# A change to a kernel

A Trainium2 kernel in Tile. Each change is traced through the code before it is run; then its result is given, and at the end why.

## The inputs

From the reference program:

~~~python
D_MODEL = 2048
BATCH = 1
SEQ = 512
DEPTH = 1
CHUNK = 64
HEAD_DIM = 128
N_HEADS_SB = 8
N_HEADS_FOX = 8
W_SB = N_HEADS_SB * HEAD_DIM
W_FOX = N_HEADS_FOX * HEAD_DIM
MIX_WIDTH = W_SB + W_FOX
IN_COLS = 3 * W_SB + 3 * W_FOX + N_HEADS_FOX
D_FF = 4 * D_MODEL
Q_BLOCK = 128
EPS = 1e-6
kernel_name = "hybrid_stickbreaking_fox_block"
_drawn_inputs = setup_inputs
def setup_inputs(seed: int = 0) -> dict:
    key = jax.random.key(seed)
    ks = jax.random.split(key, 12)
    f32 = jnp.float32
    x = jax.random.normal(ks[0], (BATCH, SEQ, D_MODEL), f32)
    g_attn = 1.0 + 0.05 * jax.random.normal(ks[1], (DEPTH, D_MODEL), f32)
    w_in = jax.random.normal(ks[2], (DEPTH, D_MODEL, IN_COLS), f32) * D_MODEL ** -0.5
    b_f = jax.random.uniform(ks[3], (DEPTH, N_HEADS_FOX), f32, 1.0, 4.0)
    g_out_sb = 1.0 + 0.05 * jax.random.normal(ks[4], (DEPTH, W_SB), f32)
    g_out_fox = 1.0 + 0.05 * jax.random.normal(ks[5], (DEPTH, W_FOX), f32)
    w_out = jax.random.normal(ks[6], (DEPTH, MIX_WIDTH, D_MODEL), f32) * MIX_WIDTH ** -0.5
    g_mlp = 1.0 + 0.05 * jax.random.normal(ks[7], (DEPTH, D_MODEL), f32)
    w_up = jax.random.normal(ks[8], (DEPTH, D_MODEL, D_FF), f32) * D_MODEL ** -0.5
    w_down = jax.random.normal(ks[9], (DEPTH, D_FF, D_MODEL), f32) * D_FF ** -0.5
    g_final = 1.0 + 0.05 * jax.random.normal(ks[10], (D_MODEL,), f32)
    return {"x": x, "g_attn": g_attn, "w_in": w_in, "b_f": b_f,
            "g_out_sb": g_out_sb, "g_out_fox": g_out_fox, "w_out": w_out,
            "g_mlp": g_mlp, "w_up": w_up, "w_down": w_down, "g_final": g_final}
def setup_inputs(seed=0):
    import zlib
    import numpy as np
    out = dict(_drawn_inputs(seed))
    spreads = {}
    factors = {}
    for name, (base, spread) in spreads.items():
        noise = np.random.default_rng([zlib.crc32(name.encode()), seed]).standard_normal(out[name].shape)
        drawn = base * np.exp(spread * noise) if base else spread * noise
        out[name] = __import__('jax').numpy.asarray(drawn.astype(out[name].dtype))
    for name, factor in factors.items():
        out[name] = (out[name] * factor).astype(out[name].dtype)
    return out
~~~

## The kernel

This version passes the check below. Parts that the changes do not touch are left out, as marked.

~~~python
from contextlib import ExitStack
import concourse.bass as bass
import concourse.tile as tile
from concourse import mybir
from concourse._compat import with_exitstack
from concourse.masks import make_identity
F32 = mybir.dt.float32
F32R = mybir.dt.float32r
AF = mybir.ActivationFunctionType
ALU = mybir.AluOpType
PSUM = bass.MemoryType.PSUM
P = 128
NT = 512
TB = NT // P
D = 2048
KC = D // P
NH = 8
# ... lines 18 to 21 left out
WSB = NH * P
O1 = 6 * WSB
NU = DFF // P // 2
NV = 3 * P
# ... lines 26 to 28 left out
def block_kernel(ctx, tc, x, g_attn, w_in, b_f, g_out_sb, g_out_fox, w_out, g_mlp, w_up, w_down, g_final, y):
    nc = tc.nc
    pe, act, dve, pool, sp = nc.tensor, nc.scalar, nc.vector, nc.gpsimd, nc.sync
    x = x[0]
    y = y[0]
    w_in, w_out, w_up, w_down = w_in[0], w_out[0], w_up[0], w_down[0]
    cp = ctx.enter_context(tc.tile_pool(name="const", bufs=1))
    wp = ctx.enter_context(tc.tile_pool(name="w", bufs=3))
# ... lines 37 to 41 left out
    lows, last_heads = [None], [None] * 5
    def split(hi, lo, src, scale=None):
        if scale is None:
            ins = act.copy(hi, src)
            lows[0] = dve.tensor_tensor(lo, src, hi.bitcast(F32), op=ALU.subtract)
        else:
            ins = act.mul(hi, src, scale)
# ... lines 49 to 51 left out
    def hi_lo(n):
# ... lines 53 to 56 left out
        return [wp.tile([P, 2 * NT], F32R, tag=f"w{c}", name=f"w{c}")[:, :n] for c in "hl"]
# ... lines 58 to 61 left out
    def rsqrt(out, v, a, b):
        act.activation(a, v, AF.Ln)
        act.activation(a, a, AF.Exp, scale=-0.5)
        dve.scalar_tensor_tensor(b, a, -0.5, v, op0=ALU.mult, op1=ALU.mult)
        dve.tensor_tensor(b, b, a, op=ALU.mult)
        dve.scalar_tensor_tensor(out, b, 1.5, a, op0=ALU.add, op1=ALU.mult)
    def row_rstd(ss, name):
        v = cp.tile([P, TB], F32, name=name + "v")
        dve.tensor_reduce(v, ss, axis=mybir.AxisListType.X, op=ALU.add)
        dve.tensor_scalar(v, v, 1.0 / D, EPS, op0=ALU.mult, op1=ALU.add)
# ... lines 72 to 101 left out
    form1 = ctx.enter_context(tc.tile_pool(name="form1", bufs=1, reuse_waits="tile"))
    h4 = [[form1.tile([P, 4, NT], F32R, tag=EARLY[2 * i + j], name=f"h{c}{i}") for j, c in enumerate("HL")] for i in range(KC // 4)]
# ... lines 104 to 107 left out
    K8 = KC // 2
    def v_columns(h):
        return 2 * WSB + h * P if h < NH else o0 + 2 * WSB + (h - NH) * P
    class Plan:
        def __init__(self):
            self.jobs = []
        def at(self, t, f, *args):
            self.jobs.append((t, len(self.jobs), f, args))
        def run(self):
            for _, _, f, args in sorted(self.jobs, key=lambda j: j[:2]):
                f(*args)
    class Piece:
        def __init__(self, src, a, b):
            self.src, self.a, self.b = src, a, b
        def load(self):
            self.raw = wp.tile([P, self.a, self.b], F32, tag="wraw", name="wraw")
            sp.dma_start(self.raw, self.src)
        def source(self):
            return self.raw
        def cast(self):
            self.hi, self.lo = (w.rearrange("p (a b) -> p a b", a=self.a) for w in hi_lo(self.a * self.b))
            act.copy(self.hi, self.source())
        def low(self):
            lows[0] = dve.tensor_tensor(self.lo, self.source(), self.hi.bitcast(F32), op=ALU.subtract)
        def plan(self, plan, load, cast, low):
            plan.at(load, self.load)
            plan.at(cast, self.cast)
            plan.at(low, self.low)
            return self
    def q_piece(i, which, half):
        h = order[i]
        c0 = (o0 if h >= NH else 0) + h % NH * P + which * WSB
        return Piece(w_in[half * K8 * P:(half + 1) * K8 * P, c0:c0 + P].rearrange("(a p) c -> p a c", p=P), K8, P)
    manual = tc.manual_schedule(engines={pe.engine, act.engine, dve.engine, sp.engine})
    manual.__enter__()
    acc_cms = [tc.tile_pool(name="acca", bufs=2, space=PSUM, reuse_waits="tile")]
    accs = [acc_cms[0].__enter__()]
    acc_turn = [0]
    class acc:
        @staticmethod
        def tile(*args, **kwargs):
            acc_turn[0] += 1
            return accs[1 - acc_turn[0] % 2].tile(*args, **kwargs)
    ps_of = {}
    def project(i, which, piece, half, k0, k1):
        if half == 0 and k0 == 0:
            ps_of[i, which] = acc.tile([P, NT], F32, tag="acc", name="accq")
        for a in range(k0, k1):
            k = half * K8 + a
            mm3(ps_of[i, which], piece.hi[:, a, :], piece.lo[:, a, :], hH[k], hL[k], k == 0, k == KC - 1)
    gp_cm = tc.tile_pool(name="gp", bufs=1, reuse_waits="tile")
# ... lines 159 to 164 stand in the diff
        vq = [stage.enter_context(tc.tile_pool(name="vq0", bufs=1, side="right", reuse_waits="tile"))]
        vps = [stage.enter_context(tc.tile_pool(name=f"v{c}", bufs=1, space=PSUM, reuse_waits="tile")) for c in "xyz"]
        HALVES = slice(0, 4), slice(4, 8)
        x1 = vf.tile([P, 2, K8, 2 * P], F32, tag="e0", name="x1")
        x11, x21 = x1[:, 0], x1[:, 1]
        x12, f5 = (vf.tile([P, K8, 2 * P], F32, tag=f"e{i}", name=name) for i, name in ((1, "x12"), (2, "f5")))
        def bank(c):
            return vps["xyz".index(c)].tile([P, 2, NT], F32, tag=c, name=f"v{c}")
        def vtile(i):
            return vq[min(i, 1)].tile([P, K8, NV], F32, tag=f"q{i}", name=f"q{i}")
        def stored(i):
            return vq[0].tile([P, 2, NV], F32, tag=f"s{i}", name=f"s{i}")
        vrows = w_in.rearrange("(s a p) c -> s p a c", s=2, p=P)
# ... lines 178 to 180 left out
        plan = Plan()
# ... lines 182 to 184 left out
        def load_x(k, n):
            i = k % 4
            sp.dma_start(x_block(k)[:, :, i * P:(i + n) * P], xq[:, :, k * P:(k + n) * P])
# ... lines 188 to 198 left out
        def x_low(k):
            dve.scalar_tensor_tensor(hL[k], turned[k], g_in[:, k:k + 1], hH[k].bitcast(F32), op0=ALU.mult, op1=ALU.subtract)
        def x_more(k):
            dve.tensor_scalar(x1[:, :, k, :], turned[k].rearrange("p (s n) -> p s n", s=2), g_in[:, k:k + 1], None, op0=ALU.mult)
        def x_right(k):
            act.mul(x12[:, k - K8, :], turned[k][:, :2 * P], g_in[:, k:k + 1])
        def x_sum(k):
            dve.scalar_tensor_tensor(f5[:, k - K8, :], turned[k][:, 2 * P:], g_in[:, k:k + 1], x21[:, k - K8, :], op0=ALU.mult, op1=ALU.add)
# ... lines 207 to 211 left out
        w_rows = w_in.rearrange("(s a p) c -> a p s c", s=2, p=P)
        c0, m = v_columns(order[0]), 2 * P + NH
        w_of = {}
        idle_ps = bank("x")
        still = wp.tile([P, 2 * NT], F32R, tag="wh", name="still")[:, :2 * P]
# ... lines 217 to 220 left out
        def keep_busy(n):
            for _ in range(n):
                pe.matmul(idle_ps[:, 0, :2 * P], still[:, :P], still, start=True, stop=True)
        def first_part(j, piece, i, part):
            for t in range(TB):
                ts = slice(t * P, (t + 1) * P)
                a, b = (hH[j], piece.hi) if part == "hh" else (hH[j], piece.lo) if part == "hl" else (hL[j], piece.hi)
                pe.matmul(first_ps[t][:, :m], a[:, ts], b[:, i, :], start=j == 0 and part == "hh", stop=False, skip_group_check=True)
        def first_values(j, piece, i, half):
            for t in (2 * half, 2 * half + 1):
# ... lines 231 to 253 stand in the diff
                 9: ((-2.59, turn_x), (-1.9, "cast"), (-1.85, x_high), (-1.6, x_right), (-1.5, "low"), (-1.4, x_low), (-1.3, x_sum))}
        for j, jobs in early.items():
            for dt, f in jobs:
                if isinstance(f, str):
                    plan.at(mm_at[j] + dt, getattr(pieces[j][0], f))
                else:
                    plan.at(mm_at[j] + dt, f, j)
        for k in range(2, K8):
            t, j = mm_at[k], k + K8
            for jj, dt in ((k, 0.0), (j, step)):
                for half in range(2):
                    plan.at(t + dt + 0.74 * half, first_values, jj, *pieces[jj], half)
            w = pieces[k][0]
            cast, low = (-2.4, -1.4) if k == 2 else (-5.36, -3.91)
# ... lines 268 to 275 stand in the diff
        plan.at(-55, columns, g_in, g_rows, KC)
        for i in range(TB + 1):
            plan.at(mm_at[2 + i] + 0.8, square_x, i // TB, i % TB, idle_ps)
        quads = {1: {}, 2: {}}
        early_11 = []
        def load_rows_of(t_, group, name, a, b=None):
            s, j = int(name[0]) - 1, int(name[1]) - 1
            c0 = v_columns(order[2 if group == 1 else 8]) + j * NV
            b = a if b is None else b
            sp.dma_start(t_[:, b:b + 2], vrows[s][:, a:a + 2, c0:c0 + NV])
        def load_quadrant(group, name, i, rows=range(0, K8, 2)):
# ... lines 287 to 290 left out
        def load_early():
            for half in range(2):
                early_11.append(vf.tile([P, 4, NV], F32, tag=f"e{5 + half}", name="early"))
# ... lines 294 to 297 left out
        TV = mm_at[KC - 1] + step - 0.2
        rows_ = xr.tile([KC + 2 * NH, P], F32, name="rows")
        def load_rows():
            i = 0
            for r in (g[0].rearrange("(h p) -> h p", p=P) for g in (g_mlp, g_out_sb, g_out_fox)):
                sp.dma_start(rows_[i:i + r.shape[0], :], r)
                i += r.shape[0]
            sp.dma_start(bf, b_f.to_broadcast([P, NH]))
        def take_rows():
            columns(g_rest, rows_, KC + 2 * NH)
            dve.tensor_scalar(g_rest[:, KC:], g_rest[:, KC:], -0.5 / P, None, op0=ALU.mult)
        plan.at(mm_at[5] + 0.5, load_rows)
        plan.at(TV + 3.05, take_rows)
        def sums_of_x(p, a):
            out, u, v = {7: (x21, x11, x21), 6: (x11, f5, x11)}[p]
            dve.tensor_tensor(out[:, a], u[:, a], v[:, a], op=ALU.subtract)
# ... lines 314 to 320 left out
        def copy_first(i, ps):
            if i == 0:
                first_v[0] = wp.tile([P, TB, 2 * P], F32, tag="wraw", name="v0")
            act.copy(first_v[0][:, 2 * i:2 * i + 2], ps[:, :, :2 * P])
            act.copy(gates[:, 2 * i:2 * i + 2], ps[:, :, 2 * P:m])
            if i == 1:
                sp.dma_start(vd[0], first_v[0])
        plan.at(TV + 5.1, copy_first, 0, Y)
        plan.at(TV + 7.8, copy_first, 1, Z)
        class Product(Piece):
            def __init__(self, p, group, a, T, first):
                self.p, self.a0, self.T, self.group = p, a, T, group
                self.a, self.b, self.first = 2, NV, first
                self.names = {1: ("11",), 2: ("21",), 3: ("22",), 5: ("11", "12", "11"), 6: ("11", "22", "11"),
                              4: ("21", "21", "11"), 7: ("12", "22", "12")}[p]
# ... lines 336 to 339 left out
            def sum(self):
                out, u, v = (quads[self.group][n][:, self.a0:self.a0 + 4] for n in self.names)
                dve.tensor_tensor(out, u, v, op=ALU.subtract)
            def left(self, k):
                p = self.p
                if p in (1, 2, 4):
                    i, j = {1: (0, 0), 2: (1, 0), 4: (1, 1)}[p]
                    return [h[k + i * K8][:, j * 2 * P:(j + 1) * 2 * P] for h in (hH, hL)]
                return [h[:, k, :] for h in S[p]]
            def multiply(self):
                ps = self.T[0]
                for t in range(2):
                    ts = slice(t * P, (t + 1) * P)
                    for i in range(2):
                        k = self.a0 + i
                        lh, ll = self.left(k)
                        mm3(ps[:, t, :NV], lh[:, ts], ll[:, ts], self.hi[:, i, :], self.lo[:, i, :],
                            self.first and k == 0, k == K8 - 1)
# ... lines 358 to 362 left out
        STARTS[2] = {p: END + i * TP for i, p in enumerate((2, 1, 5, 6, 4, 7, 3))}
# ... lines 364 to 487 left out
        def third():
            return wp.tile([P, 2, NV], F32, tag="wraw", name="s2")
        def open_quads():
            xr_cm.__exit__(None, None, None)
            vq.append(stage.enter_context(tc.tile_pool(name="vq1", bufs=1, side="right", reuse_waits="tile")))
# ... lines 493 to 497 left out
        for group in (1, 2):
# ... lines 499 to 501 left out
            T = {c: [None] for c in "xyz"}
# ... lines 503 to 522 left out
        for piece, load, cast, low in zip(first_pieces, (5.9, 6.0, END + 6 * TP), (21.1, 35.0, END + 7 * TP - 3.5), (22.55, 37.15, END + 7 * TP - 1.5)):
# ... lines 524 to 534 left out
    acc_cms.append(tc.tile_pool(name="accb", bufs=2, space=PSUM, reuse_waits="tile"))
# ... lines 536 to 541 left out
    with tc.tile_pool(name="att", bufs=1, side="right", reuse_waits="tile") as at, \
            tc.tile_pool(name="attp", bufs=1, space=PSUM, reuse_waits="tile") as atp:
# ... lines 544 to 549 left out
        plan = Plan()
# ... lines 551 to 601 left out
        class Head:
            def __init__(self, i):
                self.i, self.h = i, order[i]
# ... lines 605 to 632 left out
            def plan_fox(self, plan, t):
                h = self.h - NH
                def load():
                    self.cb = at.tile([P, NT], F32, tag="ul5", name="cb")
                    sp.dma_start(self.cb, ckd[h:h + 1, :].to_broadcast([P, NT]))
# ... lines 638 to 651 left out
                def scale():
                    dve.reciprocal(self.l, self.l)
                    for i, r in enumerate(rows(self.w)):
                        dve.tensor_scalar(r, r, self.l[:, i:i + 1], None, op0=ALU.mult)
                for dt, f in ((-4.0, load), (10.85, start), (14.6, maxed), (16.8, soft), (20.1, scale)):
# ... lines 657 to 671 left out
            def p_low(self):
                dve.tensor_tensor(self.pl, self.pt[:, :1280], self.ph.bitcast(F32), op=ALU.subtract)
# ... lines 674 to 700 left out
            def square_low(self):
                dve.tensor_tensor(self.sl, self.sq, self.sh.bitcast(F32), op=ALU.subtract)
# ... lines 703 to 710 left out
            def norm_2(self):
                gv = g_sb[:, self.h:self.h + 1] if self.h < NH else g_fx[:, self.h - NH:self.h - NH + 1]
                sq, va, ra = self.sq, self.va, self.ra
                dve.scalar_tensor_tensor(sq, self.q, P * EPS, ra, op0=ALU.add, op1=ALU.mult)
                dve.tensor_tensor(sq, sq, ra, op=ALU.mult)
                dve.scalar_tensor_tensor(va, sq, -3.0 * P, ra, op0=ALU.add, op1=ALU.mult)
                dve.scalar_tensor_tensor(mixed[:, self.h, :], self.os, gv, va, op0=ALU.mult, op1=ALU.mult)
        class WeightSums:
            def __init__(self, m, ds, place):
                self.m, self.ds, self.place, self.n = m, ds, place, len(ds) * NT
            def load(self, sides=(0, 1)):
                if 0 in sides:
                    self.b = self.place()
                    self.q = [self.b[:, i] for i in range(4)]
                for s in sides:
                    src = w_out[(2 * self.m + s) * P:(2 * self.m + s + 1) * P].rearrange("p (j c) -> p j c", j=2)
                    sp.dma_start(self.b[:, 2 * s:2 * s + 2], src[:, :, self.ds[0] * NT:self.ds[0] * NT + self.n])
            def high(self, i):
                self.both = at.tile([P, 2, NT], F32R, tag="thi", name="tboth")
                act.copy(self.both[:, 0], self.q[(0, 2)[i]][:, :NT])
            def low(self, i):
                dve.tensor_tensor(self.both[:, 1], self.q[(0, 2)[i]][:, :NT], self.both[:, 0].bitcast(F32), op=ALU.subtract)
                sp.dma_start(wraws[i][:, self.m // 2, :, self.m % 2], self.both.bitcast(F32))
            def sum(self, i):
                out, u, v = ((0, 1, 0), (1, 3, 1), (3, 3, 0), (2, 2, 3))[i]
                dve.tensor_tensor(self.q[out], self.q[u], self.q[v], op=ALU.subtract)
            def high_6(self):
                self.hi = at.tile([P, 2, NT], F32R, tag="thi", name="thi")[:, 0]
                act.copy(self.hi, self.q[3][:, :NT])
            def low_6(self):
                t2 = self.q[3][:, :NT]
                dve.tensor_tensor(t2.bitcast(F32R), t2, self.hi.bitcast(F32), op=ALU.subtract)
                sp.dma_start(whigh[:, self.m // 2, self.m % 2], self.hi.bitcast(F32))
            def store(self, q0=0, q1=4):
                sp.dma_start(wsums[:, self.m // 2, q0:q1, self.ds[0]:self.ds[0] + len(self.ds), self.m % 2],
# ... lines 746 to 769 stand in the diff
                at_ = (23.7, 24.4, 25.1, TPER + 2.4) if n > 8 else [TPER + dt for dt in (2.4, 3.1, 6.4, 7.1)]
                jobs += [(dt, lambda j=j: w.sum(j)) for j, dt in enumerate(at_)] + [(at_[-1] + 0.1, w.store)]
            for dt, f in jobs:
                plan.at(t + dt, f)
        def last_values(pieces, step, t):
            if step == 0 and t == 0:
                banks = [accs[1].tile([P, NT], F32, tag="acc", name="accv") for _ in range(2)]
                now["v"] = [banks[t_ // 2][:, t_ % 2 * 2 * P:(t_ % 2 + 1) * 2 * P] for t_ in range(TB)]
            ts = slice(t * P, (t + 1) * P)
            for i in range(4):
                k = 4 * step + i
                mm3(now["v"][t], hH[k][:, ts], hL[k][:, ts], pieces[step].hi[:, i, :], pieces[step].lo[:, i, :],
                    k == 0 and t % 2 == 0, k == KC - 1)
        def take_last_values():
# ... lines 784 to 786 left out
            last_heads[2] = lows[0]
        TRI, TPER = 0.681, 27.05
        heads = [Head(i) for i in range(2 * NH)]
        T0 = 0.0
        begin_ = [T0 - 21.8] + [T0 + 0.0 + TPER * n for n in range(2 * NH)]
        for n in range(2 * NH + 1):
            t = TPER * n
            i_s, i_o = n - 1, n - 2
            if n < 2 * NH:
                pieces = []
                for a, (which, hf) in enumerate(((0, 0), (0, 1), (1, 0), (1, 1))):
                    if n == 0 and a < 3:
# ... lines 799 to 809 stand in the diff
                    marks = [(2, 0, 2, 16.2), (2, 2, 8, 17.6), (3, 0, 4, 21.6), (3, 4, 8, 24.3)]
                for a, k0, k1, dt in marks:
                    plan.at(t + dt, project, n, (0, 0, 1, 1)[a], pieces[a], a % 2, k0, k1)
                for which, dt in ((0, 21.4 if n else 19.0), (1, TPER + 0.3)):
                    plan.at(t + dt, scale_u, n, which)
                    plan.at(t + dt + 0.75, high_u, n, which)
                    plan.at(t + dt + 1.45, low_u, n, which)
            else:
                pieces = []
                for a in range(4):
                    c = v_columns(order[2 * NH - 2])
                    k0 = 4 * a
                    w = Piece(w_in[k0 * P:(k0 + 4) * P, c:c + 2 * P].rearrange("(a p) c -> p a c", p=P), 4, 2 * P)
                    cast, low = ((-11.7, -6.9), (0.3, 3.3), (9.0, 10.0), (13.0, 14.5))[a]
                    pieces.append(w.plan(plan, t + cast - 16, t + cast, t + low))
                unit = 0
                for a in range(4):
                    for tt in range(TB):
                        dt = 1.45 * unit + (0 if unit < 2 else 1.95) + (0 if unit < 13 else 1.1)
                        plan.at(t + dt, last_values, pieces, a, tt)
                        unit += 1
# ... lines 831 to 864 left out
        for m in range(4):
            whole(m, TPER * 2 * m)
# ... lines 867 to 876 left out
    form2 = ctx.enter_context(tc.tile_pool(name="form2", bufs=1, reuse_waits="tile"))
    class form:
        @staticmethod
        def tile(*args, tag, **kwargs):
            return (form1 if tag in EARLY else form2).tile(*args, tag=tag, **kwargs)
    G_ORDER = (1, 2, 6, 5, 7, 3, 4)
    G = {p: [form.tile([P, NH, 2 * P], F32R, tag=ROOMS[2 * i + c], name=f"g{p}") for c in range(2)]
         for i, p in enumerate(G_ORDER)}
# ... lines 885 to 890 left out
    PAIRS = (0, 1, 4, 5, 6, 7, 2, 3)
    sm = ctx.enter_context(tc.tile_pool(name="sm", bufs=2, reuse_waits="tile"))
    xp_cm = tc.tile_pool(name="xp", bufs=1, reuse_waits="tile")
    xp = xp_cm.__enter__()
    ops, turns = ExitStack(), ExitStack()
    trp = turns.enter_context(tc.tile_pool(name="tr1", bufs=2, space=PSUM, side="right", reuse_waits="tile"))
    xd = [dp.tile([P, TB, NT], F32, name=f"xd{n}") for n in range(4)]
    def a_source(p, c, s=None):
# ... lines 899 to 902 left out
        if p == 6:
            dve.tensor_tensor(s, s, a11, op=ALU.subtract)
        if p == 7:
            dve.tensor_tensor(a21, a11, a21, op=ALU.subtract)
        if p == 3:
            dve.tensor_tensor(a12, a12, s, op=ALU.subtract)
# ... lines 909 to 911 left out
    class Unit:
        def __init__(self, u):
            self.u = u
            cols = slice(2 * u * P, 2 * (u + 1) * P)
            rows_ = w_up.rearrange("(a i p) f -> i p a f", i=2, p=P)
            self.rows = rows_[0][:, :, cols], rows_[1][:, :, cols]
            self.b = []
            if u >= 2:
                self.load(0)
# ... lines 921 to 940 stand in the diff
            return [w.rearrange("p (a b) -> p a b", b=P) for w in hi_lo(2 * NT)]
        def parts(self, p):
            src = self.source(p)
            hi, lo = self.room(p)
            split(hi, lo, src)
            return hi, lo
        def multiply(self, p, parts):
            hi, lo = parts
# ... lines 949 to 954 left out
            if self.both:
                narrow_first = p in (2, 3, 4)
                for narrow in (narrow_first, not narrow_first):
                    for a in PAIRS:
                        last = a == PAIRS[-1] and narrow != narrow_first
                        if narrow:
                            ins = pe.matmul(ps[:, 2 * P:], lo[:, a, :], f_parts(p, a)[0], start=False, stop=last, skip_group_check=True)
                        else:
                            ins = pe.matmul(ps, hi[:, a, :], f_both(p, a), start=a == PAIRS[0] and p in (1, 5), stop=last, skip_group_check=True)
                return ins
            if p == 2:
                pe.matmul(self.rest, hi[:, 0, :], f_parts(p, PAIRS[0])[0], start=True, stop=True, skip_group_check=True)
            for a in PAIRS:
                ins = mm3(ps, hi[:, a, :], lo[:, a, :], *f_parts(p, a), a == PAIRS[0] and p in (1, 5), a == PAIRS[-1])
            return ins
        def product(self, p):
            ins = self.multiply(p, self.parts(p))
            self.finish(p)
            return ins
# ... lines 974 to 1003 left out
        def finish(self, p):
            if self.both:
                self.copies(p)
                self.sums(p)
                if p == 3:
                    for _ in self.squares():
# ... lines 1010 to 1034 left out
    aps, bps, cps = (ops.enter_context(tc.tile_pool(name=f"{c}ps", bufs=1, space=PSUM, reuse_waits="tile")) for c in "abc")
# ... lines 1036 to 1047 left out
    def out_piece(p, db, m0):
# ... lines 1049 to 1054 left out
        else:
            raw = out_weights(p, db, m0)
# ... lines 1057 to 1065 left out
    def out_weights(p, db, m0):
        raw = wp.tile([P, 2, NT], F32, tag="wraw", name="wo")
        cols = slice(db * NT, (db + 1) * NT)
# ... lines 1069 to 1074 left out
    units, casts = [], [None]
    first_loads = [(u, k, slice(a, a + 2)) for u in range(2) for k in range(2) for a in range(0, KC // 2, 2)]
    hr, quarter = [[None, None], [None, None]], {}
    def begin(t, j, db):
# ... lines 1079 to 1081 left out
            quarter[t, j] = xp.tile([P, 2, NT], F32, tag="x2", name="x2", bufs=3)
# ... lines 1083 to 1104 left out
    def take_squares():
        t0, n, x_ = squares.pop(0)
# ... lines 1107 to 1113 left out
    for db in range(2):
# ... lines 1115 to 1138 left out
        for i, p in enumerate(G_ORDER):
            for m0 in (2,) if db == 0 and p in (1, 2) else (4, 6, 0, 2):
                ins = out_piece(p, db, m0)
# ... lines 1142 to 1154 left out
            if db == 0 and p == 5:
# ... lines 1156 to 1158 left out
                rw = ctx.enter_context(tc.tile_pool(name="rw", bufs=5, side="right", reuse_waits="tile"))
# ... lines 1160 to 1198 left out
    def form_steps(p, c, u):
        src = a_source(p, c)
        yield
        st = wp.tile([P, 2, 2, 2 * P], F32R, tag="wraw", name="st")
        act.copy(st[:, 0], src)
        yield
        dve.tensor_tensor(st[:, 1], src, st[:, 0].bitcast(F32), op=ALU.subtract)
        (g0, j0), (g1, j1) = (at_unit[u + i] for i in range(2))
        if g0 == g1:
            sp.dma_start(ufd[g0][p][:, :, j0:j0 + 2, :], st.bitcast(F32))
        else:
            for i, (g, j) in enumerate(((g0, j0), (g1, j1))):
                sp.dma_start(ufd[g][p][:, :, j, :], st[:, :, i, :].bitcast(F32))
    def last_steps(u, h):
        yield
        st = wp.tile([P, 2, NT], F32R, tag="wraw", name="su")
        act.copy(st[:, 0], hidden[0][:, u, h])
        yield
        dve.tensor_tensor(st[:, 1], hidden[0][:, u, h], st[:, 0].bitcast(F32), op=ALU.subtract)
        sp.dma_start(usd[u][:, :, h, :], st.bitcast(F32))
    ORDER = (1, 5, 2, 6, 3, 7, 4)
    UF_AT = dict(zip(ORDER, (1, 5, 6, 2, 7, 4, 3)))
# ... lines 1221 to 1223 left out
    def x2(t, n):
        return M[QUADS[t // 2][n // 2]][:, t % 2, n % 2, :]
    def load_uf(p, group):
        uf[p] = form.tile([P, 2, group[1], 2 * P], F32R, tag=f"fh{UF_AT[p]}", name=f"uf{p}")
        sp.dma_start(uf[p].bitcast(F32), ufd[group][p])
    def load_b(group, db):
# ... lines 1230 to 1232 left out
        for s in range(2):
            for j in range(2):
                t_ = rw.tile([P, n, NT], F32, tag="rw", name="wd")
                c0 = j * 2 * NT + db * NT
                sp.dma_start(t_, rows_[s][:, :, c0:c0 + NT])
                b.append(t_)
        return b
    def multiply_down(ps, p, u0, hi, lo, first, last):
        m = hi.shape[1]
        for t in range(2):
            ts = slice(t * P, (t + 1) * P)
            for u in range(m):
                mm3(ps[:, t, :], uf[p][:, 0, u0 + u, ts], uf[p][:, 1, u0 + u, ts], hi[:, u, :], lo[:, u, :],
                    first and u == 0, last and u == m - 1)
    def down_source(p, b, u0, m):
        b11, b12, b21, b22 = (t_[:, u0:u0 + m] for t_ in b)
        if p == 5:
            dve.tensor_tensor(b11, b12, b11, op=ALU.subtract)
        if p == 6:
            dve.tensor_tensor(b11, b22, b11, op=ALU.subtract)
        if p == 4:
            dve.tensor_tensor(b21, b21, b11, op=ALU.subtract)
        if p == 7:
            dve.tensor_tensor(b12, b22, b12, op=ALU.subtract)
        return {1: b11, 2: b21, 5: b11, 6: b11, 4: b21, 7: b12, 3: b22}[p]
    def down_take(p, db, ps, first):
        if first:
# ... lines 1260 to 1266 left out
    def second(p, b, db, n):
        src = down_source(p, b, 0, n)
        ps = M1[db] if p == 1 else dps.tile([P, 2, NT], F32, tag="dps", name="accd")
        for u0 in range(0, n, 2):
            m = min(2, n - u0)
            hi, lo = down_room(m)
            casts[0] = split(hi, lo, src[:, u0:u0 + m, :])
# ... lines 1274 to 1276 left out
    def add_residual(p, db):
        t0, j = {2: (0, 0), 3: (0, 1), 4: (1, 0), 7: (1, 1)}[p]
        r = wp.tile([P, 2, NT], F32, tag="wraw", name="xr")
        sp.dma_start(r, xd[2 * j + db][:, 2 * t0:2 * t0 + 2, :])
        yield
        for t in range(2):
            act.mul(r[:, t], r[:, t], v2[:, 2 * t0 + t:2 * t0 + t + 1])
        yield
        dve.tensor_tensor(M[p][:, :, db, :], M[p][:, :, db, :], r, op=ALU.add)
        if p == 7:
            dve.tensor_tensor(M[4][:, :, db, :], M[4][:, :, db, :], r, op=ALU.subtract)
    hidden = {}
    todo, sg = [], []
    old = None
    ins = units[0].multiply(1, begun[0])
    with tc.issue_after(ins.ins):
        turn_quarter(1, 0, 1)
    units[0].multiply(2, begun[1])
    units[0].finish(1)
# ... lines 1296 to 1301 stand in the diff
        for j in range(2):
            with tc.issue_after(ins.ins):
                ins = units[j].product(p)
            q = {5: 6, 6: 7, 7: 3}.get(p)
            if q is not None:
                with tc.issue_after(lows[0].ins):
                    if (q, j) != (6, 0):
                        left_form(q, 1, 1 - j)
# ... lines 1310 to 1313 left out
    dve.tensor_scalar(v2, v2, 1.0 / D, EPS, op0=ALU.mult, op1=ALU.add)
    ev = cp.tile([P, TB], F32, name="ev")
    dve.scalar_tensor_tensor(ev, v2, EPS, v2, op0=ALU.mult, op1=ALU.mult)
    xp_cm.__exit__(None, None, None)
    hx = ctx.enter_context(tc.tile_pool(name="hx", bufs=1, reuse_waits="tile"))
    more_parts.append(lambda: parts_at(hx, "hx"))
    sg_cm = tc.tile_pool(name="sg", bufs=1, reuse_waits="tile")
    sg.append(sg_cm.__enter__())
# ... lines 1322 to 1326 left out
    class FirstDown:
        def source(self, i):
            return b_first[0][:, 2 * i:min(2 * i + 2, GROUPS[0][1])]
        def room(self, i):
            m = min(2, GROUPS[0][1] - 2 * i)
            return [w.rearrange("p (a b) -> p a b", a=m) for w in hi_lo(m * NT)]
        def multiply(self, i, parts):
            multiply_down(M1[0], 1, 2 * i, *parts, i == 0, i == 1)
# ... lines 1335 to 1338 left out
    steps = [(u - i, p, n) for u in range(2, NU)
             for n, (i, p) in enumerate(((0, 1), (1, 4), (0, 5), (1, 3), (0, 6), (0, 2), (0, 7))) if u - i >= 2]
# ... lines 1341 to 1346 left out
        if w is not None and k not in srcs and k not in rooms:
            srcs[k] = w.source(p)
    def step_cast(k):
        w, p = at_step(k)
        if w is not None and k not in rooms:
            rooms[k] = w.room(p)
            act.copy(rooms[k][0], srcs[k])
    def step_low(k):
        w, p = at_step(k)
        if w is not None and k in srcs:
            hi, lo = rooms[k]
            lows[0] = dve.tensor_tensor(lo, srcs.pop(k), hi.bitcast(F32), op=ALU.subtract)
    going, later, pair_next = [], [], None
    def form_low():
        if going and going[0][1] == 2:
            next(going.pop()[0], None)
        if todo and not going:
            job = todo.pop(0)
            going.append([(form_steps if len(job) == 3 else last_steps)(*job), 1])
            next(going[0][0])
    with tc.manual_schedule(engines={pe.engine, act.engine, dve.engine}):
        for k in range(3):
            for step in (step_source, step_cast, step_low):
                step(k)
        step_source(3)
        for k in range(len(steps)):
# ... lines 1373 to 1392 left out
            if w is not None:
                w.sums(p)
                if p == 3:
                    later.append(w.squares())
# ... lines 1397 to 1411 left out
    M1.append(mps2.tile([P, 2, NT], F32, tag="m1", name="m1_1"))
# ... lines 1413 to 1417 left out
    def last_weights(n, at_):
        raw = rw.tile([P, 4, NT], F32, tag="rw", name="wl")
        f = 2 * (NU - 2)
        sp.dma_start(raw, w_down[f * P:(f + 4) * P, n * NT:(n + 1) * NT].rearrange("(a p) c -> p a c", p=P))
        for u in range(2):
            t_ = at_[u]([P, 2, 2, NT], f"ws{n}_{u}")
            ws[n, u] = (t_[:, 0], t_[:, 1])
            split(t_[:, 0], t_[:, 1], raw[:, 2 * u:2 * u + 2, :])
    def in_form(p):
        return lambda shape, name: form.tile(shape, F32R, tag=f"fh{UF_AT[p]}", name=name)
    def last_hidden(u, *tiles):
        us[u] = []
        for i in range(2):
            t_ = tiles[i]([P, 2, NT], f"us{u}_{i}")
            sp.dma_start(t_.bitcast(F32), usd[u][:, :, i, :])
            us[u].append((t_[:, 0], t_[:, 1]))
    todo += [(u, h) for u in range(2) for h in range(2)]
    pieces = [(p, db) for db in range(2) for p in (2, 3, 7, 4)]
    spare = None
    down = [(g, db, i, p, u0) for g, group in enumerate(GROUPS) for db in range(2) for i, p in enumerate(ORDER)
# ... lines 1438 to 1442 left out
    with tc.manual_schedule(engines={pe.engine, act.engine, dve.engine}):
        for k in range(-4, len(down)):
# ... lines 1445 to 1457 left out
            if 0 <= k + 2 < len(down):
                dve.tensor_tensor(rooms[k + 2][1], srcs.pop(k + 2), rooms[k + 2][0].bitcast(F32), op=ALU.subtract)
# ... lines 1460 to 1472 left out
            if g == 2 and spare is None:
                sg_cm.__exit__(None, None, None)
                spare = ctx.enter_context(tc.tile_pool(name="spare", bufs=1, reuse_waits="tile"))
            if g > 2 and pieces and i == 1 and u0 == 0:
                residual.append(add_residual(*pieces.pop(0)))
# ... lines 1478 to 1490 left out
    in_w = lambda shape, name: wp.tile(shape, F32R, tag="wraw", name=name)
    last_hidden(0, in_w, in_w)
    last_weights(0, [lambda shape, name, i=i: spare.tile(shape, F32R, name=name) for i in range(2)])
    for p in ORDER:
        second(p, bs[len(GROUPS) - 1, 1], 1, GROUPS[-1][1])
        if p == 6:
            first_ready = lows[0]
    last_low = lows[0]
    both = form.tile([P, 2, 2, NT], F32R, tag=f"fh{UF_AT[1]}", name="us1")
    last_hidden(1, *(lambda shape, name, i=i: both[:, i] for i in range(2)))
# ... lines 1501 to 1503 left out
    def last_product(t, n, *banks):
        ts = slice(t * P, (t + 1) * P)
        parts = [slice(0, NT)] if (t, n) != (TB - 1, 3) else [slice(0, 2 * P), slice(2 * P, NT)]
        for ps, cols in zip(banks, parts):
            for i in range(4):
                wh, wl = ws[n, i // 2]
                mul = mm3(ps[:, cols], *(h[:, ts] for h in us[i // 2][i % 2]), wh[:, i % 2, cols], wl[:, i % 2, cols],
                          i == 0, i == 3)
        order_ = ExitStack()
        for j, (ps, cols) in enumerate(zip(banks, parts)):
            x2_ = x2(t, n)[:, cols]
# ... lines 1515 to 1524 stand in the diff
    def mean_square(t, tile):
        v, c = tile, 4 if t < TB - 1 else 3
        dve.tensor_reduce(v, ss3[:, t, :c], axis=mybir.AxisListType.X, op=ALU.add)
        dve.tensor_scalar(v, v, 1.0 / D, ev[:, t:t + 1], op0=ALU.mult, op1=ALU.add)
    def last_row(t):
        v, a, b_ = (cp.tile([P, 1], F32, name=f"{c}3{t}") for c in "vab")
        if t < TB - 1:
            mean_square(t, v)
        else:
            dve.tensor_scalar(before_last, ss3[:, t, 3:4], 1.0 / D, before_last, op0=ALU.mult, op1=ALU.add)
            dve.tensor_scalar(v, last_sum, 1.0 / D, before_last, op0=ALU.mult, op1=ALU.add)
        act.activation(a, v, AF.Ln)
        act.activation(a, a, AF.Exp, scale=-0.5)
        dve.tensor_scalar(b_, a, v, a, op0=ALU.mult, op1=ALU.mult)
        dve.tensor_scalar(v, b_, -3.0, a, op0=ALU.add, op1=ALU.mult)
        rows_ = y[t * P:(t + 1) * P]
        if t < TB - 1:
            for i, q in enumerate((sp, act)):
                m = M[QUADS[t // 2][i]][:, t % 2]
                if t < 2:
                    act.mul(m, m, v)
                else:
# ... lines 1547 to 1553 stand in the diff
            act.mul(m[2][:, 2 * P:], m[2][:, 2 * P:], v)
            dve.tensor_scalar(m[2][:, :2 * P], m[2][:, :2 * P], v, None, op0=ALU.mult)
            for n, q in ((3, sp), (1, act), (0, sp), (2, act)):
                q.dma_start(rows_[:, n * NT:(n + 1) * NT], m[n])
    with tc.issue_after(first_ready.ins):
        closing(0, (2, 2, 1), (6, 6, 1))
    with tc.issue_after(last_low.ins):
        last_weights(1, [in_form(5), in_form(2)])
        closing(1, (2, 2, 1), (6, 6, 1))
        for n in (2, 3):
            closing(n - 2, (3, 3, 6), (3, 3, 5))
            last_weights(n, [in_form(6), in_form(3)] if n == 2 else [in_form(7), in_form(4)])
# ... lines 1566 to 1572 stand in the diff
    for n in range(4):
        two = two_banks(n)
        for t in range(2):
            last_product(t, n, two[:, t])
    for db in range(2):
        closing(db, (7, 7, 6), (4, 4, 7), (7, 7, 5))
    for t in range(2):
        last_row(t)
    four, mul = [], None
    for t in range(2, TB):
        for n in range(4):
            if t == 2:
                four.append(two_banks(n))
            banks = [four[n][:, t - 2]] + ([four[1][:, 0]] if (t, n) == (TB - 1, 3) else [])
            with ExitStack() as order_:
                if mul is not None:
                    order_.enter_context(tc.issue_after(mul.ins))
                mul, ins = last_product(t, n, *banks)
            if (t, n) == (TB - 1, 2):
                mean_square(t, before_last)
        with tc.issue_after(ins.ins):
# ... lines 1594 to 1596 left out
_INS = ["x", "g_attn", "w_in", "b_f", "g_out_sb", "g_out_fox", "w_out", "g_mlp", "w_up", "w_down", "g_final"]
_OUTS = [((1, 512, 2048), "float32")]
def kernel(**inputs):
# ... lines 1600 to 1606 left out
    for name in _INS:
        a = _np.ascontiguousarray(inputs[name])
        arrays[f"in_{name}_dram"] = a
        args.append(nc.dram_tensor(f"in_{name}_dram", a.shape, _mybir.dt.from_np(a.dtype), kind="ExternalInput").ap())
    for i, (shape, dtype) in enumerate(_OUTS):
        dt = _mybir.dt.from_np(_np.dtype(dtype))
        args.append(nc.dram_tensor(f"out_{i}_dram", shape, dt, kind="ExternalOutput").ap())
# ... lines 1614 to 1618 left out
~~~

## The check

Each version is built for the chip and then run in the instruction-level simulator with its race detector on. The run must end, and the outputs must be finite and agree with the reference within bounds. A version can fail by a data race, a semaphore race, a deadlock, NaN or inf, wrong values, a read of memory that it has not written, or a refusal by the build. The simulator fills memory that was never written with NaN and refuses most reads of bytes that still belong to an earlier tile. Tile gives a tile its slot at its first write; tiles of one tag take their slots in the order in which the code first writes them, while other ready work may be reordered; a deadlock over slots is found when the kernel is built.

## Change 1, to the kernel above

~~~diff
--- before.py
+++ after.py
@@ -159,6 +159,7 @@
     gp = gp_cm.__enter__()
     onesr = gp.tile([P, P], F32R, name="onesr")
     cq = gp.tile([P, TB, NH], F32, name="cq")
+    gp.tile([P, 96], F32, name="pad3")
     first_pieces = [q_piece(0, which, half) for which, half in ((0, 0), (0, 1), (1, 0))]
     with ExitStack() as stage:
         vf = stage.enter_context(tc.tile_pool(name="vf", bufs=1, reuse_waits="tile"))
@@ -231,23 +232,42 @@
                 ts = slice(t * P, (t + 1) * P)
                 mm3(first_ps[t][:, :m], hH[j][:, ts], hL[j][:, ts], piece.hi[:, i, :], piece.lo[:, i, :], j == 0, j == KC - 1)
         seq = [0, 1, K8, K8 + 1] + [j for k in range(2, K8) for j in (k, k + K8)]
-        t0, step = 6.5, 1.93
+        t0, step = 5.9, 1.93
         mm_at = {j: t0 + step * n for n, j in enumerate(seq)}
-        pieces = {}
-        for j in (0, K8, 1, K8 + 1):
-            pieces[j] = Piece(w_rows[j % K8][:, j // K8:j // K8 + 1, c0:c0 + m], 1, m), 0
+        pieces, room = {}, {}
+        class Placed(Piece):
+            def __init__(self, raw):
+                self.raw, self.a, self.b = raw, *raw.shape[1:]
+        def load_pair(raw, src):
+            sp.dma_start(raw, src)
+        early_w = [vf.tile([P, K8 * 2 * P], F32, tag=f"e{i}", name="wfirst")[:, :6 * m].rearrange("p (a b) -> p a b", b=m) for i in (3, 4)]
+        for i, j in enumerate((0, 1, K8, K8 + 1)):
+            pieces[j] = Placed(early_w[0][:, i:i + 1]), 0
         for k in range(2, K8):
-            w = Piece(w_rows[k][:, :, c0:c0 + m], 2, m)
+            if k < 6:
+                room[k] = early_w[0][:, 4:6] if k == 2 else early_w[1][:, 2 * k - 6:2 * k - 4]
+                w = Placed(room[k])
+            else:
+                w = Piece(w_rows[k][:, :, c0:c0 + m], 2, m)
             pieces[k], pieces[k + K8] = (w, 0), (w, 1)
-        begin = [(load_x, 0, 2), (pieces[0][0].load,), (pieces[1][0].load,), (load_x, 8, 2), (pieces[8][0].load,), (load_x, 2, 2),
-                 (pieces[9][0].load,), (pieces[2][0].load,), (load_x, 10, 2), (load_x, 4, 4), (pieces[3][0].load,), (load_x, 12, 4)]
+        def load_w(k):
+            if k in room:
+                load_pair(room[k], w_rows[k][:, :, c0:c0 + m])
+            else:
+                pieces[k][0].load()
+        def load_first_w(s):
+            load_pair(early_w[0][:, 2 * s:2 * s + 2],
+                      w_in[s * K8 * P:s * K8 * P + 2 * P, c0:c0 + m].rearrange("(a p) c -> p a c", p=P))
+        begin = [(load_x, 0, 1), (load_first_w, 0), (load_x, 1, 1), (load_x, 8, 2), (load_first_w, 1), (load_x, 2, 2), (load_w, 2),
+                 (load_x, 10, 2), (load_w, 3), (load_x, 4, 4), (load_w, 4), (load_x, 12, 4)]
         for i, (f, *args) in enumerate(begin):
             plan.at(-50 + i, f, *args)
         for j in seq[:4]:
             for part, wait in zip(("hh", "hl", "lh"), (0.0, 0.6, 1.1)):
                 plan.at(mm_at[j] + wait, first_part, j, *pieces[j], part)
         plan.at(-58.0, keep_busy, 9)
-        plan.at(1.6, keep_busy, 3)
+        plan.at(-54.5, keep_busy, 1)
+        plan.at(1.0, keep_busy, 5)
         early = {0: ((-5.0, turn_x), (-4.1, "cast"), (-4.0, x_high), (-3.9, "low"), (-3.5, x_low), (-3.3, x_more)),
                  1: ((-1.83, turn_x), (-1.8, "cast"), (-1.75, x_high), (-1.7, "low"), (-1.6, x_low), (-1.5, x_more)),
                  8: ((-1.16, turn_x), (-1.1, "cast"), (-1.05, x_high), (-1.0, "low"), (-0.9, x_low), (-0.5, x_sum), (-0.4, x_right)),
@@ -268,8 +288,8 @@
             jobs = [(-2.95, turn_x, k), (-2.2, x_high, k), (-1.5, x_low, k), (-0.75, x_more, k),
                     (-1.02, turn_x, j), (-0.3, x_high, j), (0.4, x_right, j), (0.85, x_low, j), (1.6, x_sum, j),
                     (cast, w.cast), (low, w.low)]
-            if k > 3:
-                jobs.append((-14.0, w.load))
+            if k > 4:
+                jobs.append((-14.0, load_w, k))
             for dt, f, *args in jobs:
                 plan.at(t + dt, f, *args)
         plan.at(-60, settle)
@@ -746,24 +766,27 @@
                              self.b[:, q0:q1].rearrange("p q (d c) -> p q d c", c=NT))
         def whole(m, t):
             w = WeightSums(m, (0, 1), lambda: mixed[:, :NH].rearrange("p (q a) n -> p q (a n)", a=2))
-            loads, first, second = ((-15.0, 2.7), (21.5, 22.3, TPER + 3.3), (TPER + 1.75, TPER + 2.5, TPER + 6.7)) if m else \
-                ((20.5, 20.6), (TPER + 1.75, TPER + 2.5, TPER + 3.3), (TPER + 5.8, TPER + 6.6, TPER + 7.3))
+            loads, first, second = ((-15.0 if m > 1 else -13.5, 2.7), (21.5, 22.3, TPER + 3.3), (TPER + 1.75, TPER + 2.5, TPER + 6.7)) if m else \
+                ((20.5, 20.6), (TPER + 1.75, TPER + 2.5, TPER + 4.5), (TPER + 10.0, TPER + 10.7, TPER + 7.0))
             for i in range(2):
                 plan.at(t + loads[i], w.load, (i,))
             for i, at_ in enumerate((first, second)):
                 for dt, f in zip(at_, (w.high, w.low, w.sum)):
                     plan.at(t + dt, f, i)
-            for dt, f in ((second[2] + 0.1, lambda: w.store(0, 2)), (TPER + 9.2, lambda: w.sum(2)), (TPER + 17.5, lambda: w.sum(3)),
+            for dt, f in ((second[2] + 0.1, lambda: w.store(0, 2)), (TPER + (9.2 if m else 11.5), lambda: w.sum(2)), (TPER + (17.5 if m else 21.0), lambda: w.sum(3)),
                           (2 * TPER + 1.75, w.high_6), (2 * TPER + 2.5, w.low_6), (2 * TPER + 2.6, lambda: w.store(2, 4))):
                 plan.at(t + dt, f)
         def half(m, d, n):
             t = TPER * n
             w = WeightSums(m, (d,), lambda: at.tile([P, 2, 1280], F32, tag="ws", name="ws")
                            .rearrange("p a b -> p (a b)")[:, :4 * NT].rearrange("p (q n) -> p q n", q=4))
-            jobs = [(17.6 if n == 8 else 8.3, w.load)]
+            def load():
+                with tc.issue_after(lows[0].ins):
+                    w.load()
+            jobs = [(17.6 if n == 8 else 8.3, load if n == 7 else w.load)]
             if d == 0:
                 c, a = (23.2, (1.75, 2.4, 3.1, 3.8, 5.6, 6.4)) if n > 7 else (16.4, (5.5, 6.3, 7.0, 9.0, 12.0, 17.4))
-                jobs += [(c, lambda: w.high(0)), (c + 0.7, lambda: w.low(0)), (c + 1.2, lambda: w.sum(0)), (c + 2.0, lambda: w.sum(1))]
+                jobs += [(c, lambda: w.high(0)), (c + 0.7, lambda: w.low(0)), (c + 1.2, lambda: w.sum(0)), (c + 2.0 if n > 7 else TPER + 3.5, lambda: w.sum(1))]
                 jobs += [(TPER + dt, f) for dt, f in zip(a, (lambda: w.high(1), lambda: w.low(1), lambda: w.sum(2), lambda: w.sum(3), w.high_6, w.low_6))]
                 jobs += [(TPER + a[-1] + 0.1, w.store)]
             else:
@@ -799,11 +822,12 @@
                         pieces.append(first_pieces[a])
                         continue
                     cast, low = ((-11.7, -6.9), (0.3, 5.4), (5.6, 10.9), (12.45, 13.95))[a]
-                    if n == 1 and a == 0:
-                        cast, low = -7.0, -5.0
+                    load = cast - 16 if n != 2 or a else -21.4
+                    if n == 1:
+                        load = -23.0 if a == 0 else load
+                        cast, low = ((-7.0, -5.0), (-3.0, -2.0), (2.9, 3.9), (8.5, 9.5))[a]
                     if n == 0:
-                        cast, low = 16.3, 18.2
-                    load = cast - 16 if n != 2 or a else -21.4
+                        cast, low, load = 16.3, 18.2, 0.3
                     pieces.append(q_piece(n, which, hf).plan(plan, t + load, t + cast, t + low))
                 marks = [(0, 0, 1, 0.0), (0, 1, 6, 2.6), (0, 6, 8, 8.4), (1, 0, 8, 9.75), (2, 0, 8, 15.2), (3, 0, 4, 20.6), (3, 4, 8, 24.4)]
                 if n == 0:
@@ -921,20 +945,29 @@
                 self.load(1)
             self.A = None
             self.both = u >= 2
+            self.summed = False
         def load(self, i, a=slice(0, KC // 2)):
             if a.start == 0:
                 self.raw = rw.tile([P, KC // 2, 2 * P], F32, tag="rw", name="wu")
                 self.b.append([self.raw[:, :, j * P:(j + 1) * P] for j in range(2)])
             sp.dma_start(self.raw[:, a], self.rows[i][:, a])
+        def sums_ahead(self):
+            (b11, b12), (b21, b22) = self.b
+            dve.tensor_tensor(b11, b12, b11, op=ALU.subtract)
+            dve.tensor_tensor(b12, b22, b12, op=ALU.subtract)
+            self.summed = True
         def source(self, p):
             (b11, b12), (b21, b22) = self.b
-            if p == 5:
+            if p == 5 and not self.summed:
                 dve.tensor_tensor(b11, b12, b11, op=ALU.subtract)
             if p == 6:
                 dve.tensor_tensor(b11, b22, b11, op=ALU.subtract)
             if p == 4:
-                dve.tensor_tensor(b21, b21, b11, op=ALU.subtract)
-            if p == 7:
+                with ExitStack() as order_:
+                    if self.summed:
+                        order_.enter_context(tc.issue_after(lows[0].ins))
+                    dve.tensor_tensor(b21, b21, b11, op=ALU.subtract)
+            if p == 7 and not self.summed:
                 dve.tensor_tensor(b12, b22, b12, op=ALU.subtract)
             return {1: b11, 2: b21, 5: b11, 6: b11, 4: b21, 7: b12, 3: b22}[p]
         def room(self, p):
@@ -1296,6 +1329,8 @@
     units[0].finish(2)
     for p in (1, 2):
         ins = units[1].product(p)
+    for unit in units[:2]:
+        unit.sums_ahead()
     left_form(4, 1, 0)
     left_form(5, 1, 0)
     for p in (5, 6, 7, 4, 3):
@@ -1515,10 +1550,12 @@
             ins = dve.tensor_tensor(x2_, x2_, ps[:, cols], op=ALU.add)
             junk = spare.tile([P, NT], F32, tag="junk", name="junk3")
             act.activation(junk[:, cols], x2_, AF.Square, accum_out=last_sum if j else ss3[:, t, n:n + 1])
-            if len(parts) == 1:
+            if (t, n) == (TB - 1, 2):
+                dve.tensor_tensor(last_pieces[0], x2_, gf[:, n * NT:(n + 1) * NT], op=ALU.mult)
+            elif len(parts) == 1:
                 pool.tensor_tensor(x2_, x2_, gf[:, n * NT:(n + 1) * NT], op=ALU.mult)
             else:
-                scaled = dve.tensor_tensor(last_piece[:, cols], x2_, gf[:, n * NT:(n + 1) * NT][:, cols], op=ALU.mult)
+                scaled = dve.tensor_tensor(last_pieces[1][:, cols], x2_, gf[:, n * NT:(n + 1) * NT][:, cols], op=ALU.mult)
                 order_.enter_context(tc.issue_after(scaled.ins))
         order_.close()
         return mul, ins
@@ -1547,7 +1584,7 @@
                     dve.tensor_scalar(m, m, v, None, op0=ALU.mult)
                 q.dma_start(rows_[:, i * 2 * NT:(i + 1) * 2 * NT].rearrange("p (a b) -> p a b", a=2), m)
         else:
-            m = [x2(t, 0), x2(t, 1), x2(t, 2), last_piece]
+            m = [x2(t, 0), x2(t, 1), *last_pieces]
             act.mul(m[1], m[1], v)
             dve.tensor_scalar(m[3], m[3], v, None, op0=ALU.mult)
             dve.tensor_scalar(m[0], m[0], v, None, op0=ALU.mult)
@@ -1566,7 +1603,7 @@
     gf = form.tile([P, D], F32, tag="fl3", name="gf")
     sp.dma_start(gf, g_final.unsqueeze(0).to_broadcast([P, D]))
     act.mul(gf, gf, -0.5)
-    last_piece = spare.tile([P, NT], F32, name="last")
+    last_pieces = [wp.tile([P, 2 * NT], F32, tag="wh", name="last0")[:, :NT], spare.tile([P, NT], F32, name="last")]
     homes = [(mps, "m1"), (mps2, "m1"), (dps, "dps"), (dps, "dps")]
     def two_banks(i):
         return homes[i][0].tile([P, 2, NT], F32, tag=homes[i][1], name="acce")
~~~

### Trace

1. Hunks in diff order.
 - `gp` gains an unnamed-variable tile "pad3" [P, 96] F32, never written.
 - The first stage: `t0` goes 6.5 to 5.9; pieces 0, 1, 8, 9 and pairs 2..5 become `Placed` views of two `vf` tiles, tags "e3" and "e4"; `load_pair`, `load_w`, `load_first_w` are new; `keep_busy` plans change.
 - The load threshold goes from `k > 3` to `k > 4`.
 - `whole`/`half` times change, and a `load` with `issue_after` is added for n == 7.
 - q-piece cast and low times for n == 1 change.
 - `Unit.summed`, `sums_ahead`, and guards in `source` are added.
 - `unit.sums_ahead()` is called for units 0 and 1 after p = 1, 2.
 - `last_pieces` is two tiles, one `wp` tag "wh", one `spare`; DVE replaces GpSimd at (3, 2).

2. pad3. It is a tile with no write and no read. Tile gives a slot at first write, so the tile takes no data role. The pool may still reserve 384 bytes per partition for its tag. The total cannot be formed from the printed lines, and the growth is small.

3. Shapes of the first weights. m = 2*128 + 8 = 264. An early_w tile is [P, 8*256 = 2048] F32, sliced to 6*264 = 1584 columns and viewed as [P, 6, 264]. That fits in 2048. Tags "e3" and "e4" hold 8 KiB per partition, the same as "e1" [P, 8, 256]. Whether e3 and e4 existed before stands in left-out lines; quadrants of 8*256 floats are plausible there, and "e5"/"e6" hold [P, 4, NV], 6 KiB.

4. Indices. early_w[0]: slots 0, 1, 2, 3 go to j = 0, 1, 8, 9; slots 4:6 to k = 2. early_w[1] uses 2k-6:2k-4: k = 3 gives 0:2, k = 4 gives 2:4, k = 5 gives 4:6. Nothing overlaps. `load_first_w(0)` fills slots 0:2 from rows 0..255: slot a holds rows a*128 + p, matching j = 0, 1. `load_first_w(1)` fills slots 2:4 from rows 1024..1279, matching j = 8, 9. The old source `w_rows[a][:, s]` with "(s a p) c -> a p s c", p = 128, gives row s*1024 + a*128 + p. They agree.

5. Does `Placed` supply everything cast and low use? `cast` uses `self.a`, `self.b`, `source()`. `*raw.shape[1:]` gives (1, 264) or (2, 264), and `self.raw, self.a, self.b = raw, *raw.shape[1:]` unpacks three values. `hi_lo(528)` slices 1024. `act.copy(self.hi, self.source())` matches [P, a, 264]. These names are set before use.

6. Is every room loaded before it is read? begin loads first_w 0, first_w 1, load_w 2, 3, 4 at -50 onward; the loop loads `k > 4`, so k = 5, 6, 7 at mm_at[k] - 14. seq index of k is 4 + 2(k-2): k = 5 is index 10, mm_at = 5.9 + 19.3 = 25.2, load at 11.2, cast at 25.2 - 5.36 = 19.84. k = 6 and 7 go through `Piece.load`. The loop over k, with `w = pieces[k][0]`, uses `w.cast` once per pair. Each x block: load_x(0,1), (1,1), (8,2), (2,2), (10,2), (4,4), (12,4) covers 0..15. In `load_x`, `i = k % 4`: k = 1 gives i = 1, slice P:2P, inside the `x_block(1)` block. If `x_block` allocates on a new block when i == 0, k = 1 reuses block 0. Its body is left out; k = 2 with n = 2 was used the same way before, so block lookup for a nonzero i already occurs.

7. The planned order of casts with respect to wh/wl slots. `wp` has bufs 3 and the tags "wh"/"wl". `settle` at -60 and `still` take the first wh slot. `still` is read by `keep_busy(5)` at 1.0; casts: mm_at[0] = 5.9, cast of 0 at 1.8; mm_at[1] = 7.83, cast 6.03. The last printed keep_busy is at 1.0, ahead of the cast at 1.8 in plan order. The fourth wh, for j = 9 with `still` as the first, must wait for `still`'s PE reads, issued earlier on PE. No cycle. `idle_ps` is also used by square_x from mm_at[2] + 0.8, later than PE's keep_busy at 1.0.

8. Reuse of e3 and e4 later. `load_early` uses e5, e6. A later tile of tag e3 or e4 would be first written after `wfirst` in code order, and a DMA on SP into it waits until the last readers, cast and low. k = 5's low is at 25.2 - 3.91 = 21.29. The SP queue is in plan order: a load into tag e4 placed before the k = 5 load at 11.2 would take the e4 slot ahead of part of wfirst's readers. early_w[1]'s load of k = 5 at 11.2 would then sit behind a DMA that waits for wfirst to be released, whose release needs the k = 5 cast: a deadlock. The plan times of later e3/e4 tiles are in left-out lines. Printed quadrant consumers are at TV = mm_at[15] + 1.73, about 42, so nothing printed puts such a load before 11.2.

9. SP order for k = 6, 7 wraw. `wraw` is 3 slots. Fewer wraw tiles are used early now; the k = 6 load is at 29.06 - 14 = 15.06 and k = 7's at 18.92. first_pieces load after TV, later than both. Three slots: k = 6 and k = 7 each take a free one, and k = 7's cast is 32.92 - 5.36 = 27.56. k = 5's load at 11.2 is ahead. No cycle among printed jobs. Previously wraw was fuller and this was tighter.

10. `whole` with m = 0: first = (28.8, 29.55, 31.55) and second = (37.05, 37.75, 34.05). zip with (high, low, sum): high(1) at 37.05, low(1) 37.75, sum(1) at 34.05. So sum(1) runs before high(1). Does sum(1) change what high(1) reads? sum(1): q[3] = q[1]... the tuple (1, 3, 1): out q1 = q3 - q1. high(1) reads q[2]. sum(2): q3 = q3 - q0 at 38.55; sum(3): q2 = q2 - q3 at 48.05, after low(1) at 37.75. sum(0): q0 = q1 - q0 at 31.55, after low(0) at 29.55, and before sum(1) at 34.05 which overwrites q1. Good. store(0, 2) at second[2] + 0.1 = 34.15 writes q0, q1; both done. sum(2) reads q0 and q3 unchanged. high_6 at 55.85 reads q3. Values hold.

11. The tag "thi" with bufs=1 in `at`: high(0) at 28.8, low(0) 29.55 stores by DMA; high(1) at 37.05 follows. Other thi users: high_6 at 2 * TPER + 1.75, and `half`, with n at 7 and beyond, far off in time. For m = 0 the other whole(1) starts at 54.1 + 21.5. Each high is followed by its own low, since `self.both` is rebound only by high. mixed[:, :NH] is the buffer for all m: whole(1) load 0 at 54.1 - 13.5 = 40.6? whole(0) still uses q0, q1 there only for its store at 34.15; sum(2) at 38.55 reads q0. sum(3) at 48.05 reads q2, q3. load (0,) writes b[:, 0:2]; it is issued at 40.6, after sum(2). The same holds with -15 at 39.1. load (1,) at 56.8 follows store(2, 4) at 54.1 + 2.6 = 56.7. Order is kept by program order and Tile dependencies.

12. `half` with n > 7 or n == 7: the sum(1) time. For d == 0, n ≤ 7: c = 16.4; high(0) 16.4, low(0) 17.1, sum(0) 17.6, sum(1) at TPER + 3.5 = 30.55; then high(1) TPER + 5.5, low(1) +6.3, sum(2) +7.0. sum(1) q1 = q3 - q1 precedes sum(2)'s rewrite of q3. Good. The closure `load` refers to w of this call; `lows[0]` is a DVE instruction and the DMA is on SP. `issue_after` adds an edge only on instructions of `ins`'s engine, so an SP DMA gets none, and no cycle comes from it.

13. n == 1 pieces. load = -23.0 for a = 0; others cast_old - 16 = -15.7, -10.4, -3.55; cast -7.0, -3.0, 2.9, 8.5. load is computed from the old cast, before the override. In absolute time (TPER 27.05): loads 4.05, 11.35, 16.65, 23.5; n == 0 a = 3 load 0.3, cast 16.3, low 18.2. wraw order: p03 at 0.3, p10 at 4.05, p11 at 11.35, p12 at 16.65. p12 needs p03 freed at 18.2. p13 at 23.5 needs p10, low at 22.05. n == 2 a = 0: 54.1 - 21.4 = 32.7 needs p11, low 25.05. Consistent. The wh slots: casts p03 16.3, p10 20.05, p11 24.05, p12 29.95, p13 35.55. p12's cast takes p03's slot, freed by project(0, marks 3) up to 24.3, earlier in PE order. p13 at 35.55 needs p10, freed by marks (0, 6, 8) at 27.05 + 8.4 = 35.45, issued before. Next, n = 2 a = 0 cast at 54.1 - 11.7 = 42.4 needs p11, whose mark is 36.8. p12's first use 42.25. Order closes, barring other left-out wp wh users.
 The tightest is p13's cast at 35.55 against PE 35.45: ACT waits for PE's 35.45 job; does that PE job wait on ACT work after 35.55? It needs p10's hi and lo, cast at 20.05. No.

14. sums_ahead. It performs b11 = b12 - b11 and b12 = b22 - b12. Original order in the loop for units 0, 1: 5, 6, 7, 4, 3. p5: b11 = b12 - b11; p6: b11 = b22 - b11; p7: b12 = b22 - b12; p4: b21 = b21 - b11. After p1 and p2 products, b11 and b21 raw are consumed. Doing p7's sum early: b12 is read by p5 (before) and p7 only; p6 reads b22 and b11. p3 reads b22. Values agree. `begun` for unit 0 covers p1 and p2, both traced before. Units 2 and on have summed False and order 1, 4, 5...; at p 4 the ExitStack is empty. For summed units, p4's subtract is ordered after lows[0], an earlier DVE instruction, harmless.

15. `last_pieces[0]`: wp tag "wh" [P, 1024] F32, sliced to 512. Tag slot is 4 KiB with F32R of the same size. It is written at (3, 2). "wh" users after this allocation: none printed beyond; `second` for the last group uses `down_room`, left out, and traced earlier. First write takes a slot whose old tile has been read by then. closing is left out; if it used wh it would be traced before, and slots in bufs = 3 leave others.
 `m = [x2(t, 0), x2(t, 1), *last_pieces]` has four entries; m[2] is [P, 512], used as `m[2][:, 2 * P:]` and `[:, :2 * P]`. DMA of m[2] follows. The old GpSimd write of x2(3, 2) in place is replaced; x2 is read also by the Square. mean_square reads ss3 and ev, not x2. The name `last_piece` has no printed user left. The else branch cols: `last_pieces[1][:, cols]`.

16. Is (3, 2) in `len(parts) == 1`? yes, parts = [slice(0, 512)], x2_ [P, 512], gf columns 1024:1536. Shapes match last_pieces[0]. For DVE, all SBUF, legal at partition 0.

17. Weighing. The riskiest new access is the e3/e4 placing, where a later tile of these tags could be planned between partial fills; the printed load times put k = 5 at 11.2 and its low at 21.29, ahead of the printed quadrant work, and e3/e4 owners are not printed. The second is p13's slot, closed by the mark at 8.4. No printed fault remains, and the forecast is a pass.

Verdict before the run: it passes the check (chance of passing: 82 in 100).

### Result

The version passed the check. It also gave the right result on a Trainium2 chip.

## Why change 1 passed

A near version deadlocked:

~~~text
DeadlockException: Deadlock detected!
Tile last_17024 (needed by I-17347, InstTensorTensor from kernel.py::1558) is waiting for a slot of tag 'last' (without tag= or offset=, a tile's tag is its name) of pool 'spare' (bufs=1); all of that tag's slots are held by last_17023.
If the tiles on a line above must be live at the same time, raise bufs= for their tag or give some of them another tag.
  line 1651, in kernel: with _tile.TileContext(nc, schedule_with_timeline_sim=True) as tc:
~~~

From that version to this one:

~~~diff
--- before.py
+++ after.py
@@ -767,6 +767,6 @@
         def whole(m, t):
             w = WeightSums(m, (0, 1), lambda: mixed[:, :NH].rearrange("p (q a) n -> p q (a n)", a=2))
-            loads, first, second = ((-15.0, 2.7), (21.5, 22.3, TPER + 3.3), (TPER + 1.75, TPER + 2.5, TPER + 6.7)) if m else \
-                ((20.5, 20.6), (TPER + 1.75, TPER + 2.5, TPER + 4.5), (TPER + 10.0, TPER + 10.7, TPER + 13.0))
+            loads, first, second = ((-15.0 if m > 1 else -13.5, 2.7), (21.5, 22.3, TPER + 3.3), (TPER + 1.75, TPER + 2.5, TPER + 6.7)) if m else \
+                ((20.5, 20.6), (TPER + 1.75, TPER + 2.5, TPER + 4.5), (TPER + 10.0, TPER + 10.7, TPER + 7.0))
             for i in range(2):
                 plan.at(t + loads[i], w.load, (i,))
@@ -774,5 +774,5 @@
                 for dt, f in zip(at_, (w.high, w.low, w.sum)):
                     plan.at(t + dt, f, i)
-            for dt, f in ((second[2] + 0.1, lambda: w.store(0, 2)), (TPER + (9.2 if m else 17.0), lambda: w.sum(2)), (TPER + (17.5 if m else 21.0), lambda: w.sum(3)),
+            for dt, f in ((second[2] + 0.1, lambda: w.store(0, 2)), (TPER + (9.2 if m else 11.5), lambda: w.sum(2)), (TPER + (17.5 if m else 21.0), lambda: w.sum(3)),
                           (2 * TPER + 1.75, w.high_6), (2 * TPER + 2.5, w.low_6), (2 * TPER + 2.6, lambda: w.store(2, 4))):
                 plan.at(t + dt, f)
@@ -1604,5 +1604,5 @@
     sp.dma_start(gf, g_final.unsqueeze(0).to_broadcast([P, D]))
     act.mul(gf, gf, -0.5)
-    last_pieces = [spare.tile([P, NT], F32, name="last") for _ in range(2)]
+    last_pieces = [wp.tile([P, 2 * NT], F32, tag="wh", name="last0")[:, :NT], spare.tile([P, NT], F32, name="last")]
     homes = [(mps, "m1"), (mps2, "m1"), (dps, "dps"), (dps, "dps")]
     def two_banks(i):
~~~

The weakest place is the pair of buffers for the last row block. At `(t, n) == (TB - 1, 2)` DVE writes `last_pieces[0]`; at n = 3 it writes `last_pieces[1]`. Both are read only afterwards, in `last_row`, through `m = [x2(t, 0), x2(t, 1), *last_pieces]`, for scaling and output DMAs. Both must therefore be live together.

The near version built both with `spare.tile([P, NT], F32, name="last") for _ in range(2)`. With no `tag=` the tag is the name, and `spare` has bufs=1. The message says the same: last_17024, needed by I-17347 (InstTensorTensor), waits for the single slot of 'last', held by last_17023. It places I-17347 at kernel.py line 1558, which by the numbering of the diff for change 1 is the `scaled = dve.tensor_tensor(last_pieces[1]...` write. The holder is freed only by readers in `last_row`. Their `v` uses `last_sum`, which comes from a Square of what the second half's DVE add writes. `issue_after` puts that add behind `scaled`, so the cycle closes.

The passing version gives the first piece `tag="wh"` of `wp` (bufs=3, 4 KiB a slot) and the second 'last' of `spare`. Neither waits for the other. The other lines that differ move plan times in `whole` and do not touch the tag 'last'. By the printed times they mend a second fault, which the build stopped short of: in the near version the load for m = 1 at 54.1 - 15.0 = 39.1 rewrites q0 and q1 in `mixed` before m = 0 uses them in sum(1) at 40.05, the store at 40.15 and sum(2) at 44.05. The rule comes from the message and the stated tag semantics: tiles live together need separate slots. Both a simulator run and a chip run gave the right result.

The trace in hindsight. Step 15 decided it: it placed the first piece in "wh" and kept four entries in `m`, but never asked whether the two pieces must be live together, and step 17 ranked the e3/e4 views as riskiest instead.

Step 7 is false: "The fourth wh, for j = 9". Counting `still`, then casts at 1.8, 6.03 and 8.66, the fourth is j = 8; j = 9 casts at 9.79.

Step 8 is false: "about 42". mm_at[15] = 5.9 + 15 × 1.93 = 34.85, so TV = 36.58; still after 11.2.

Step 14 is false in "order 1, 4, 5..." for units 2 and on. `steps` pairs p = 4 and p = 3 with `u - i` for i = 1, so they belong to the unit before, and one unit's order is 1, 5, 6, 2, 7, 4, 3. The b21 sum for p = 4 therefore still follows the b11 sum of p = 6. The step also calls raw b21 consumed after p = 2; p = 4 still reads it, but `sums_ahead` does not write b21.

Steps 8, 11 and 15 rested on left-out lines (the e3/e4 owners, the `half` calls, `closing`); the pass settles that no failure came from them in the simulator.

To carry over. When one late buffer becomes two that are both read after both are written, check that the two tiles, if of one pool, have different tags or enough bufs; without `tag=` or `offset=`, a shared name in one pool is a shared tag.
